# A change to a kernel

A Trainium2 kernel in raw Bass. Each change is traced through the code before it is run; then its result is given, and at the end why.

## The inputs

From the reference program:

~~~python
D_MODEL = 1024
BATCH = 1
SEQ = 512
DEPTH = 1
MEM_LEN = 256
RET_HEADS = 4
RET_HEAD_DIM = 128
RET_WIDTH = RET_HEADS * RET_HEAD_DIM
DIFF_HEADS = 4
DIFF_HALF_DIM = 64
DIFF_V_DIM = 2 * DIFF_HALF_DIM
DIFF_WIDTH = DIFF_HEADS * DIFF_V_DIM
MIX_WIDTH = RET_WIDTH + DIFF_WIDTH
IN_COLS = 4 * RET_WIDTH + 3 * DIFF_WIDTH
MEM_HEADS = 4
MEM_HEAD_DIM = D_MODEL // MEM_HEADS
D_FF = 2816
CHUNK = 128
Q_BLOCK = 128
EPS = 1e-6
NEG_BIG = -1e30
NEG_INF = -1e30
BIG = 1e30
NSA_HEADS = 16
NSA_GROUPS = 4
NSA_HPG = NSA_HEADS // NSA_GROUPS
NSA_DH = 64
NSA_SCALE = NSA_DH ** -0.5
CMP_BLOCK = 32
CMP_STRIDE = 16
CMP_HIDDEN = 128
SEL_BLOCK = 64
SEL_TOPK = 16
N_LOCAL_FORCED = 2
WINDOW = 512
SEL_QBLOCK = 32
WIN_QBLOCK = 128
ML_HEADS = 4
ML_DH = 128
ML_CHUNK = 64
CONV_WIDTH = 4
MEM_DH = 128
MEM_SCALE = MEM_DH ** -0.5
D_FF_2 = -(-8 * D_MODEL // (3 * 256)) * 256
N_BRANCH = 3
NSA_Q = NSA_HEADS * NSA_DH
NSA_KV = NSA_GROUPS * NSA_DH
ML_W = ML_HEADS * ML_DH
def setup_inputs(seed=0):
    out = dict(first_inputs(seed))
    for name, value in second_inputs(seed + 1).items():
        if name != "x":
            out[name + "_2"] = value
    return out
def setup_inputs(seed=0):
    import zlib
    import numpy as np
    out = dict(_drawn_inputs(seed))
    spreads = {}
    factors = {'norm_ffn1': 3.304,
     'ret_norm': 5.545,
     'diff_q_norm': 4.184,
     'diff_k_norm': 4.155,
     'diff_norm': 3.497,
     'norm_mem_q': 8.0,
     'norm_mem_kv': 8.0,
     'mem_q_norm': 8.0,
     'mem_k_norm': 8.0,
     'norm_ffn2': 6.054,
     'cmp_pe_k_2': 64.0,
     'ml_conv_b_2': 28.545,
     'g_mem_2': 5.377,
     'cmp_w1_k_2': 5.018,
     'cmp_w2_k_2': 5.064,
     'cmp_pe_v_2': 8.0,
     'ml_head_g_2': 8.0}
    for name, (base, spread) in spreads.items():
        noise = np.random.default_rng([zlib.crc32(name.encode()), seed]).standard_normal(out[name].shape)
        drawn = base * np.exp(spread * noise) if base else spread * noise
        out[name] = __import__('jax').numpy.asarray(drawn.astype(out[name].dtype))
    for name, factor in factors.items():
        out[name] = (out[name] * factor).astype(out[name].dtype)
    return out
~~~

## The kernel

This version passes the check below. Parts that the changes do not touch are left out, as marked.

~~~python
from contextlib import ExitStack, contextmanager
import numpy as np
import concourse.bass as bass
from concourse import mybir
F32 = mybir.dt.float32
F32R = mybir.dt.float32r
ACT = mybir.ActivationFunctionType
ALU = mybir.AluOpType
AX = mybir.AxisListType
P = 128
D = 1024
T = 512
M = 256
KD = D // P
# ... lines 15 to 17 left out
KF = FF // P
EPS = 1e-6
NEG = -1e30
HEADS = 4
CMP_L, CMP_S, CMP_N = 32, 16, 31
GROUPS = 4
# ... lines 24 to 33 left out
C_GATEB = C_HEAD + HEADS * C_HEADN
C_PE = C_GATEB + 8
NPAR = C_PE + CMP_L
# ... lines 37 to 52 left out
OUT_Z = dict(products=4, free0=2, free1=2, squares=4, sums=4)
ADD_Z = dict(stats=1, free3=1, rcp=1, rinv=1, dve=KD, xs=KD, squares=KD, sums=KD, cleared=1)
ADD_Z_LAST = dict(stats=1, free3=1, rcp=1, rinv=1, dve=KD, xs=KD)
MEM_NORM = dict(stats=1, free3=1, rcp=1, rinv=1, mems=1)
RET = dict(products=4, splits=4, highs=4, free0=2, free1=1, free2=1, strips=1, scores=4, free4=2, free5=2, outs=1, free7=1,
           stats=2, free3=2, sqs=1, rcp=1, rinv=1, dve=1, cats=1)
LAM = dict(stats=1, free3=1, dve=3)
DIFF = dict(products=3, splits=3, highs=3, free0=1, free1=1, free2=1, strips=1, stats=3, free3=3, sqs=3, rcp=3, rinv=3,
            scores=8, free4=4, free5=4, negmax=8, exps=8, dve=16, probs=4, turned=4, free6=4,
            outs=1, free7=1, cats=1)
MEM1 = dict(products=6, splits=2, highs=2, free0=2, free1=2, free2=1, stats=2, free3=2, sqs=2, rcp=2, rinv=2,
# ... lines 64 to 73 stand in the diff
          free5=2, outs=1, turned=1, free6=1, free7=1, sqs=1, stats=1, free3=1, rcp=1, rinv=1, cats=1)
MEM2 = dict(products=3, splits=1, highs=1, free0=1, free1=1, free2=1, scores=4, free4=2, free5=2, negmax=4, exps=4,
            dve=4, probs=4, turned=4, free6=4, outs=1, free7=1)
MERGE = dict(products=6, splits=3, highs=3, free0=3, free1=3, dve=2)
STREAM = [
    (KF // 2, FFN_UP, [8] * 4), (2, FFN_DOWN, [*DOWN] * 4),
# ... lines 80 to 86 stand in the diff
def slots_used(panels):
    return panels if panels <= SLOTS else RING
def slot_loads(events):
    panels = events.get("products", 0)
    return [(s, panels // slots_used(panels)) for s in range(slots_used(panels))] if panels else []
# ... lines 92 to 95 left out
    def at(self, name, more=0):
        value = self.base.get(name, 0) + more
        if self.turn is not None and self.events.get(name, 0):
            value = self.turn * self.events[name] + value
        return value
    def past(self, events, turns=1):
        for name, k in events.items():
            self.base[name] = self.base.get(name, 0) + k * turns
        for slot, k in slot_loads(events):
            self.base[f"loads{slot}"] = self.base.get(f"loads{slot}", 0) + k * turns
# ... lines 106 to 113 left out
def build(nc, xT, memT, mem2T, par, con, tab, headtab, w8, w6, w4, gatew, cmpw1, cmpw2, outT):
    with ExitStack() as ctx:
        def sb(name, *shape):
            return ctx.enter_context(nc.sbuf_tensor(name, [P, *shape], F32))
# ... lines 118 to 121 left out
        bank = [ctx.enter_context(nc.psum_tensor(f"bank{b}", [P, 512], F32)) for b in range(8)]
        x = sb("x", KD, T)
        hhi, hlo = sbr("hhi", KD, T), sbr("hlo", KD, T)
        hid = sb("hid", KF, T)
# ... lines 126 to 130 left out
        params = sb("params", NPAR)
# ... lines 132 to 134 left out
        w2 = sb("w2", P + 64)
# ... lines 136 to 138 left out
        silu = sb("silu", 3, T)
        qs = sb("qs", 2, T)
        ks = sb("ks", 2, T)
        vs = sb("vs", T)
        PT = sb("PT", TT, T)
        sc = sb("sc", 2, T)
        ex = sb("ex", 3, T)
        lanes = sb("lanes", 64)
        hp = sb("hp", 16)
        gates = sb("gates", TT, 48)
        ggate = sb("ggate", TT, 12)
# ... lines 150 to 157 stand in the diff
        o_sb = sb("o_sb", 2, T)
        big8 = big[:, :].rearrange("p (k t) -> p k t", k=KD)
        w1c = big[:, :].rearrange("p (l h) -> p l h", l=CMP_L)
        sq = sc
        xp = ex[:, :, :].rearrange("p a t -> p (a t)")[:, 0:2 * (T + 3)].rearrange("p (c t) -> p c t", c=2)
# ... lines 163 to 169 stand in the diff
        negmax, esum = lanes[:, 0:2], lanes[:, 4:7]
        nlam, dn_gain, rsm = lanes[:, 8:9], lanes[:, 9:10], lanes[:, 10:13]
        pebias = lanes[:, 14:16]
        le = lanes[:, 16:18]
        lprod = lanes[:, 18:20]
        maxs = lanes[:, 20:22]
        nought = lanes[:, 53:54]
# ... lines 177 to 185 left out
        twins = sem("key_twins_copied")
        stored = sem("stored")
        free = [sem(f"bank{b}_free") for b in range(8)]
        products = sem("panel_products")
        stats = sem("sums_over_partitions")
        scores = sem("scores_made")
        turned = sem("probs_turned")
        outs = sem("attention_out")
        gates_made = sem("gates_made")
# ... lines 195 to 199 left out
        probs = sem("probabilities")
# ... lines 201 to 204 left out
        dves = sem("vector_steps")
# ... lines 206 to 211 left out
        acts = sem("scalar_steps")
        sums = sem("square_sums")
        cleared = sem("sum_cleared")
        highs = sem("panel_high_parts")
        splits = sem("panels_split")
        heads = sem("head_tables")
        zeros_set = sem("zeros_set")
        block = ctx.enter_context(nc.Block())
        @block.sync
        def _(sp):
# ... lines 222 to 225 left out
            for phase, (turns, events, ktiles) in enumerate(STREAM):
# ... lines 227 to 229 left out
                if phase == 0:
                    for j in range(c):
                        sp.dma_start(slot[j][:, 0:8, :], w8[j]).then_inc(loaded[j], 16)
# ... lines 233 to 235 left out
                with n.turns(sp, turns - first, events) as i:
                    for j, k in enumerate(ktiles):
# ... lines 238 to 240 left out
                        src = source[k][bass.ds(at, 1)].rearrange("a p k c -> p (a k) c")
# ... lines 242 to 246 left out
            done = TOTAL["xs"] - KD
            for k in range(KD):
                sp.wait_ge(xs, done + k + 1)
                sp.dma_start(outT[k], x[:, k, :]).then_inc(stored, 16)
            sp.wait_ge(stored, 16 * KD)
# ... lines 252 to 258 stand in the diff
                pool.wait_ge(stats, n.at("stats", stat))
                pool.memset(ssum[:, :], 0.0).then_inc(cleared, 1)
            def add_square(k, parity, width=T):
                pool.wait_ge(squares, n.at("squares", k + 1))
                pool.wait_ge(sums, n.at("sums", k))
                pool.tensor_tensor(ssum[:, 0:width], ssum[:, 0:width], sq[:, parity, 0:width],
                                   ALU.add).then_inc(sums, 1)
            def sum_tiles(stat, width=T):
# ... lines 267 to 274 left out
            def split(nth, j, product=None):
                if product != "act":
                    pool.wait_ge(loaded[j], 16 * n.at(f"loads{j}", 1))
                    pool.wait_ge(products, n.at("products", product))
                w, (high, low) = slot[j][:, 0:KD, :], (parts[nth % 2][:, c, :, :] for c in range(2))
                if product != "act":
                    pool.tensor_tensor(high, w, nought.unsqueeze(2).to_broadcast([P, KD, P]), ALU.add).then_inc(highs, 1)
                pool.wait_ge(highs, n.at("highs", nth + 1))
                pool.tensor_tensor(low, w, high.bitcast(F32), ALU.subtract).then_inc(splits, 1)
            def split_turns(turns, events, panels, last=None, between=None):
                with n.turns(pool, turns, events) as i:
                    for nth, j in enumerate(panels):
                        split(nth, j, "act" if last is None else last[nth] if nth < 2 else panels[nth - 2] + 1)
                        if nth == 1 and between is not None:
                            between(i)
# ... lines 290 to 313 left out
            split_turns(HEADS, DIFF, range(3), (0, 0))
# ... lines 315 to 317 left out
            split_turns(HEADS, MEM1, (4, 5), (-1, 0))
            cleared_before_turns()
            sum_in_turns(2, OUT_X, 4)
            n.past(NORM)
            ffn(FFN_DOWN, True)
            sum_tiles(1)
# ... lines 324 to 335 stand in the diff
                pool.tensor_copy(hp[:, 12:16], acol[:, bass.ds(i, 1), :].rearrange("p a t -> p (a t)"))
                pool.tensor_copy(hp[:, 0:C_HEADN],
                                 params[:, bass.ds(C_HEAD + i * C_HEADN, C_HEADN)]).then_inc(heads, 1)
            split_turns(HEADS, ML, range(4), (0, 0), head_params)
            with n.turns(pool, HEADS, MEM2):
                split(0, 0, -1)
            split_turns(KD, MERGE, (0, 2, 4))
# ... lines 343 to 349 left out
        def _(pe):
            n = Counts()
            def panel(j, out, moving, stationary_tokens=False, k0=0, ks_=KD, start=True, stop=True, load=1):
                pe.wait_ge(loaded[j], 16 * n.at(f"loads{j}", load))
# ... lines 354 to 363 left out
            def h_panel(nth, out, stationary_tokens=False, ready=None):
                high, low = (parts[nth % 2][:, c, :, :] for c in range(2))
                pe.wait_ge(splits, n.at("splits", nth + 1))
                if stationary_tokens:
                    for t in range(TT):
                        tokens = slice(t * P, (t + 1) * P)
                        for k in range(KD):
                            pe.matmul(out(t), hhi[:, k, tokens], high[:, k, :], start=(k == 0), stop=False)
                            pe.matmul(out(t), hhi[:, k, tokens], low[:, k, :], start=False, stop=False)
                            mm = pe.matmul(out(t), hlo[:, k, tokens], high[:, k, :], start=False, stop=(k == KD - 1))
                else:
                    for k in range(KD):
                        if ready is not None:
                            pe.wait_ge(hhis, ready - KD + k + 1)
                        pe.matmul(out, high[:, k, :], hhi[:, k, :], start=(k == 0), stop=False)
                        pe.matmul(out, low[:, k, :], hhi[:, k, :], start=False, stop=False)
                    for k in range(KD):
                        if ready is not None:
                            pe.wait_ge(hlos, ready - KD + k + 1)
                        mm = pe.matmul(out, high[:, k, :], hlo[:, k, :], start=False, stop=(k == KD - 1))
                mm.then_inc(products, 1)
            def emptied(b, more=0):
                pe.wait_ge(free[b], n.at(f"free{b}", more))
            def stat(k, matrix, *sources):
                emptied(3, k)
                width = sources[0].shape[1]
# ... lines 390 to 392 left out
                mm.then_inc(stats, 1)
# ... lines 394 to 430 left out
            def turn_probs(k, tile, source, p):
                pe.wait_ge(probs, n.at("probs", p))
                emptied(6, k)
                for b in range(tile):
                    mm = pe.transpose(bank[6][:, b * P:(b + 1) * P], source[:, b * P:(b + 1) * P], ident)
                mm.then_inc(turned, 1)
# ... lines 437 to 449 left out
            with n.turns(pe, HEADS, RET):
# ... lines 451 to 468 left out
                mm.then_inc(outs, 1)
# ... lines 470 to 475 left out
            pe.matmul(bank[3][:, 0:2], ones[0:64, :], lprod[0:64, :], start=True, stop=True).then_inc(stats, 1)
            n.past(LAM)
            with n.turns(pe, HEADS, DIFF):
# ... lines 479 to 501 left out
                causal_out(bank[7], lambda j: vs[:, j * P:(j + 1) * P]).then_inc(outs, 1)
# ... lines 503 to 508 left out
            with n.turns(pe, HEADS, MEM1):
# ... lines 510 to 534 left out
                for c in range(2):
# ... lines 536 to 539 left out
                    mm.then_inc(outs, 1)
# ... lines 541 to 557 left out
            mm.then_inc(gates_made, 1)
# ... lines 559 to 563 left out
            mm.then_inc(stats, 1)
# ... lines 565 to 571 left out
            mm.then_inc(turned, 1)
            emptied(6, 1)
            emptied(3, 1)
            for t in range(TT):
                mm = pe.matmul(bank[3][:, 4 * t:4 * t + 4], rows[0:4, 0, t * P:(t + 1) * P], ident[0:4, 0:4],
# ... lines 577 to 615 stand in the diff
                            half = slice(64 * odd, 64 * odd + 64)
                            emptied(4 + odd, i)
                            for pair in range(2):
                                mm = pe.matmul(bank[4 + odd][:, pair * 32:pair * 32 + CMP_N],
                                               qs[half, pair, i * P:(i + 1) * P], kc2[half, :],
                                               start=True, stop=True)
# ... lines 622 to 628 stand in the diff
                for s in range(NJ + 3):
                    if s < NJ:
                        head, br, i = s // 8, s // 4 % 2, s % 4
                        half = slice(64 * (head % 2), 64 * (head % 2) + 64)
                        b = 4 + s % 2
                        emptied(b, 4 + s // 2)
                        pe.matmul(bank[b][:, 0:(i + 1) * P], qs[half, head // 2, i * P:(i + 1) * P],
# ... lines 636 to 642 stand in the diff
                        half = slice(64 * (head % 2), 64 * (head % 2) + 64)
                        mm = causal_out(bank[7][half, :], lambda j: vs[:, j * P + 64 * br:j * P + 64 * br + 64],
                                        start=False)
# ... lines 646 to 652 stand in the diff
                scores_of(s, [ident[0:4, s % 4:s % 4 + 1].to_broadcast([4, P])],
                          [rows[0:4, 1 if s < 4 else 3, :]], T)
            n.past(SPREAD)
            with n.turns(pe, HEADS, ML):
                emptied(0)
                h_panel(0, bank[0][:, :])
                emptied(1)
                h_panel(1, bank[1][:, :])
                emptied(0, 1)
                h_panel(2, bank[0][:, :])
# ... lines 663 to 668 left out
                for j in range(TT + 1):
                    if j < TT:
                        scores_of(j, [ks[:, 0, j * P:(j + 1) * P]], [qs[:, 0, j * P:T]], T - j * P)
                    if j >= 1:
# ... lines 673 to 676 left out
                        if j == TT:
                            mm.then_inc(outs, 1)
                        mm = pe.matmul(bank[6][:, a * P:T], ones, PT[:, a, a * P:T],
                                       start=(a == 0), stop=(j == TT))
                mm.then_inc(turned, 1)
# ... lines 682 to 684 left out
            with n.turns(pe, HEADS, MEM2):
# ... lines 686 to 704 left out
                mm.then_inc(outs, 1)
# ... lines 706 to 723 left out
        def _(act):
            n = Counts()
            act.dma_start(params[:, :], par).then_inc(params_loaded, 16)
# ... lines 727 to 731 left out
            act.dma_start(w1c[:, :, :], cmpw1).then_inc(cmp_loaded, 16)
            act.dma_start(w2[:, :], cmpw2).then_inc(cmp_loaded, 16)
# ... lines 734 to 740 left out
            def head_square(k, half, source, read):
                act.wait_ge(stats, n.at("stats", read))
                act.activation(sqh[:, half, 0:source.shape[1]], source, ACT.Square).then_inc(sqs, 1)
            def copy(out, source, b, scale=1.0):
                act.activation(out, source, ACT.Copy, scale=scale).then_inc(free[b], 1)
# ... lines 746 to 757 left out
            def high_part(nth, j, product, load=1):
                act.wait_ge(loaded[j], 16 * n.at(f"loads{j}", load))
                if product is not None:
                    act.wait_ge(products, n.at("products", product))
                act.activation(parts[nth % 2][:, 0, :, :], slot[j][:, 0:KD, :], ACT.Copy).then_inc(highs, 1)
            def norm(ffn=False):
                if ffn:
                    for u in range(2):
                        high_part(u, u, u - RING if n.base.get("products", 0) else None)
                root(0)
                for k in range(KD):
                    act.wait_ge(h32s, n.at("h32s", k + 1))
                    act.activation(hhi[:, k, :], h32[:, k, :], ACT.Copy).then_inc(hhis, 1)
                n.past(NORM)
            def ffn_up():
# ... lines 773 to 786 stand in the diff
                for k in range(KD):
                    square(k, k % 2, memh[:, k, :])
                n.past(SQUARES)
                ffn_up()
# ... lines 791 to 794 left out
            def exponential(k, width):
                act.wait_ge(negmaxs, n.at("negmax", k + 1))
                act.activation(ex[:, k % 3, 0:width], sc[:, k % 2, 0:width], ACT.Exp, bias=negmax[:, k % 2:k % 2 + 1],
                               accum_out=esum[:, k % 3:k % 3 + 1]).then_inc(exps, 1)
            def place_turned(k, i, blocks):
                act.wait_ge(turned, n.at("turned", k + 1))
                copy(PT[:, 0:blocks, i * P:(i + 1) * P],
                     bank[6][:, 0:blocks * P].rearrange("p (a b) -> p a b", a=blocks), 6)
# ... lines 803 to 809 left out
            def load_strip(i):
                act.wait_ge(cats, n.at("cats"))
                act.dma_start(strip[:, :], headtab[bass.ds(i, 1)].rearrange("a p t -> p (a t)")).then_inc(strips, 16)
            with n.turns(act, HEADS, RET) as i:
# ... lines 814 to 820 left out
                act.activation(silu[:, 0, :], bank[0][:, :], ACT.Silu).then_inc(free[0], 1)
                act.wait_ge(outs, n.at("outs", 1))
                copy(o_sb[:, 0, :], bank[7][:, :], 7)
                act.wait_ge(free[3], n.at("free3", 1))
                head_square(0, 0, o_sb[:, 1, :], 1)
                root(0)
            act.wait_ge(stats, n.at("stats", 1))
            act.activation(le, bank[3][:, 0:2], ACT.Exp).then_inc(free[3], 1)
            n.past(LAM)
            with n.turns(act, HEADS, DIFF) as i:
# ... lines 831 to 844 left out
                act.wait_ge(outs, n.at("outs", 1))
# ... lines 846 to 850 left out
            with n.turns(act, HEADS, MEM1) as i:
                for c in range(2):
                    act.wait_ge(products, n.at("products", c + 1))
                    act.wait_ge(stats, n.at("stats"))
# ... lines 855 to 859 left out
                for c in range(2):
                    act.wait_ge(products, n.at("products", c + 5))
                    act.wait_ge(stats, n.at("stats", 1))
# ... lines 863 to 870 left out
                for c in range(2):
                    act.wait_ge(outs, n.at("outs", c + 1))
# ... lines 873 to 884 left out
            act.wait_ge(gates_made, 1)
            g4 = bank[2][:, 0:TT * 56].rearrange("p (t c) -> p t c", t=TT)
            act.activation(gates[:, :, :], g4[:, :, 0:48], ACT.Sigmoid).then_inc(acts, 1)
            act.wait_ge(free[2], n.at("free2", 1))
            act.activation(lf[:, 3, :, :], ifp[:, :, 4:8], ACT.Abs).then_inc(acts, 1)
            act.wait_ge(acts, 2)
            act.activation(lf[:, 3, :, :], lf[:, 3, :, :], ACT.Exp, scale=-1.0).then_inc(acts, 1)
            act.wait_ge(acts, 3)
            act.activation(lf[:, 3, :, :], lf[:, 3, :, :], ACT.Ln, bias=1.0).then_inc(acts, 1)
# ... lines 894 to 905 stand in the diff
                copy(qs[:, 0, :], bank[0][:, :], 0, 64 ** -0.5)
# ... lines 907 to 928 stand in the diff
                        c4 = sc[:, s % 2, 0:P].rearrange("p (a b) -> p a b", a=4)[:, :, 0:CMP_N]
# ... lines 930 to 936 stand in the diff
                        act.wait_ge(negmaxs, n.at("negmax", s + 1))
                        width = (s % 4 + 1) * P
                        act.activation(ex[:, s % 3, 0:width], sc[:, s % 2, 0:width], ACT.Exp,
# ... lines 940 to 946 stand in the diff
                        copy(hid[:, bass.ds(i * 2 + pair, 1), :].rearrange("p a t -> p (a t)"), bank[7][:, :], 7)
                act.wait_ge(outs, n.at("outs", 2))
                copy(hid[:, bass.ds(i * 2 + 1, 1), :].rearrange("p a t -> p (a t)"), bank[7][:, :], 7)
            for s in range(8):
                act.wait_ge(scores, n.at("scores", s + 1))
                copy((negM if s < 4 else emb)[:, s % 4, :], bank[4 + s % 2][:, :], 4 + s % 2,
# ... lines 953 to 955 left out
            with n.turns(act, HEADS, ML):
                act.wait_ge(heads, n.at("heads", 1))
# ... lines 958 to 960 left out
                for c, dst in ((0, qs), (1, ks)):
                    act.wait_ge(dves, n.at("dve", 4 * c + 4))
                    act.activation(dst[:, 0, :], o_sb[:, c, :], ACT.Silu, bias=hp[:, 8 + c:9 + c]).then_inc(convs, 1)
# ... lines 964 to 968 left out
                for j in range(TT):
                    act.wait_ge(dves, n.at("dve", 9 + j))
                    act.activation(hid[:, 18 + j, 0:T - j * P], hid[:, 18 + j, 0:T - j * P], ACT.Exp).then_inc(exps, 1)
                act.wait_ge(turned, n.at("turned", 1))
                act.activation(var[:, :], bank[6][:, :], ACT.Abs).then_inc(free[6], 1)
                act.wait_ge(free[7], n.at("free7", 1))
                head_square(0, 0, o_sb[:, 0, :], 0)
                root(0)
            with n.turns(act, HEADS, MEM2) as i:
# ... lines 978 to 988 left out
                act.wait_ge(outs, n.at("outs", 1))
                copy(hid[:, bass.ds(i + 12, 1), :].rearrange("p a t -> p (a t)"), bank[7][:, :], 7)
            with n.turns(act, KD, MERGE):
                high_part(0, 0, -1)
                high_part(1, 2, -3)
                for j in range(3):
# ... lines 995 to 997 left out
                    act.wait_ge(free[1], n.at("free1", j) if j < 1 else n.at("free1", j - 1))
# ... lines 999 to 1013 left out
        def _(dve):
            n = Counts()
            def reciprocal_mean(k, r, scale, eps, width=T):
                dve.wait_ge(stats, n.at("stats", k + 1))
                dve.tensor_scalar(var[:, 0:width], bank[3][:, 0:width], scale, eps, ALU.mult, ALU.add).then_inc(free[3], 1)
                dve.wait_ge(free[3], n.at("free3", k + 1))
                dve.reciprocal(var[:, 0:width], var[:, 0:width]).then_inc(rcp, 1)
# ... lines 1021 to 1023 left out
            def apply_norm(g):
                for k in range(KD + 2):
                    if k < KD:
                        scaled(h32[:, k, :], x[:, k, :], params[:, g + k:g + k + 1]).then_inc(h32s, 1)
# ... lines 1028 to 1038 left out
            def ffn_up():
                with n.turns(dve, KF // 2, FFN_UP) as i:
                    for u in range(2):
                        dve.wait_ge(free[0], n.at("free0", u + 1))
# ... lines 1043 to 1045 left out
            def norm_memory(g):
                reciprocal_mean(0, 0, 1.0 / D, EPS, M)
                for k in range(KD):
                    last = scaled(memh[:, k, :], memh[:, k, :], params[:, g + k:g + k + 1], M)
                last.then_inc(mems, 1)
# ... lines 1051 to 1074 left out
            def normalise(k, width, gate=None, d_more=0, e_more=0):
# ... lines 1076 to 1079 left out
                if gate is None:
                    dve.tensor_scalar(e, e, rsm[:, k % 3:k % 3 + 1], None, ALU.mult).then_inc(probs, 1)
                else:
                    dve.tensor_scalar(e, e, rsm[:, k % 3:k % 3 + 1], gate, ALU.mult, ALU.mult).then_inc(probs, 1)
# ... lines 1084 to 1095 left out
            with n.turns(dve, HEADS, RET) as i:
                dve.wait_ge(products, n.at("products", 2))
                dve.tensor_copy(ks[:, 0, :], bank[1][:, :]).then_inc(free[1], 1)
# ... lines 1099 to 1104 left out
                dve.wait_ge(stats, n.at("stats", 1))
                dve.wait_ge(free[7], n.at("free7", 1))
# ... lines 1107 to 1109 left out
                scaled(o_sb[:, 1, :], o_sb[:, 1, :], params[:, C_RET:C_RET + 1]).then_inc(dves, 1)
                dve.wait_ge(dves, n.at("dve", 1))
                dve.wait_ge(free[0], n.at("free0", 2))
                dve.tensor_tensor(tile(hid, i), o_sb[:, 1, :], silu[:, 0, :], ALU.mult).then_inc(cats, 1)
            dve.tensor_tensor(lprod[0:64, :], params[0:64, C_LAM:C_LAM + 2], params[0:64, C_LAM + 2:C_LAM + 4],
                              ALU.mult).then_inc(dves, 1)
            dve.tensor_scalar(dn_gain, params[:, C_DN:C_DN + 1], 1.0 - LAM_INIT, None, ALU.mult).then_inc(dves, 1)
            dve.wait_ge(free[3], n.at("free3", 1))
# ... lines 1118 to 1120 left out
            with n.turns(dve, HEADS, DIFF) as i:
                reciprocal_mean(0, 0, 1.0, 64 * EPS)
                scaled(qs[:, 0, :], bank[0][:, :], params[:, C_DQ:C_DQ + 1]).then_inc(free[0], 1)
                reciprocal_mean(1, 1, 1.0 / 64, EPS)
                scaled(ks[:, 0, :], bank[1][:, :], params[:, C_DK:C_DK + 1]).then_inc(free[1], 1)
                dve.wait_ge(strips, 16 * n.at("strips", 1))
                for s in range(8 + 1):
                    if s < 8:
                        width = (s // 2 + 1) * P
                        masked_scores(s, width, strip[:, T - width:T])
                    if s >= 1:
                        a, row, m = s - 1, (s - 1) // 2, (s - 1) % 2
                        width = (row + 1) * P
# ... lines 1134 to 1139 left out
                        else:
                            dve.tensor_scalar(r, r, nlam, None, ALU.mult).then_inc(dves, 1)
                            dve.wait_ge(dves, n.at("dve", 2 * a + 2))
                            dve.scalar_tensor_tensor(o_sb[:, row % 2, 0:width], e, r, ex[:, (a - 1) % 3, 0:width],
                                                     ALU.mult, ALU.add).then_inc(probs, 1)
                reciprocal_mean(2, 2, 1.0 / P, EPS)
                scaled(tile(hid, i + HEADS), bank[7][:, :], dn_gain).then_inc(free[7], 1)
                dve.wait_ge(free[7], n.at("free7", 1))
# ... lines 1148 to 1150 left out
            with n.turns(dve, HEADS, MEM1):
                reciprocal_mean(0, 0, 1.0 / M, EPS, M)
                for c in range(2):
                    scaled(ks[:, c, 0:M], bank[c][:, 0:M], params[:, C_MK + c:C_MK + c + 1], M).then_inc(free[c], 1)
                reciprocal_mean(1, 1, 1.0, M * EPS)
                for c in range(2):
                    scaled(qs[:, c, :], bank[c][:, :], params[:, C_MQ + c:C_MQ + c + 1]).then_inc(free[c], 1)
# ... lines 1158 to 1169 left out
            for k in range(KD):
                scaled(x[:, k, :], x[:, k, :], params[:, G_OUT + k:G_OUT + k + 1]).then_inc(xs, 1)
            n.past(RESCALE)
            norm(G_PRE2)
            dve.wait_ge(acts, 1)
# ... lines 1175 to 1178 left out
            dve.wait_ge(free[2], n.at("free2", 1))
            dve.tensor_scalar(lf[:, 0, :, :], ifp[:, :, 4:8], 0.0, None, ALU.min).then_inc(dves, 1)
            dve.wait_ge(dves, n.at("dve", 1))
            dve.wait_ge(acts, 4)
            dve.tensor_tensor(lf[:, 1, :, :], lf[:, 0, :, :], lf[:, 3, :, :], ALU.subtract).then_inc(dves, 1)
            dve.tensor_tensor(lf[:, 2, :, :], lf[:, 3, :, :], lf[:, 0, :, :], ALU.subtract).then_inc(dves, 1)
            dve.wait_ge(turned, n.at("turned", 1))
            dve.tensor_copy(rows[0:4, 0, :], bank[6][0:4, :]).then_inc(free[6], 1)
            dve.wait_ge(free[6], n.at("free6", 1))
            dve.tensor_tensor_scan(rows[0:4, 1, :], rows[0:4, 0, :], rows[0:4, 0, :], 0.0, ALU.max,
                                   ALU.max).then_inc(dves, 1)
            dve.wait_ge(dves, n.at("dve", 4))
            dve.wait_ge(stats, n.at("stats", 1))
            dve.tensor_tensor(rows[0:4, 2, :], bank[3][0:4, :], rows[0:4, 1, :], ALU.add).then_inc(free[3], 1)
# ... lines 1193 to 1206 stand in the diff
                        c4 = sc[:, s % 2, 0:P].rearrange("p (a b) -> p a b", a=4)[:, :, 0:CMP_N]
                        add = tables[:, K_CADD + s * CMP_N:K_CADD + (s + 1) * CMP_N]
                        for odd in range(2):
                            dve.wait_ge(scores, n.at("scores", 2 * s + odd + 1))
                            dve.tensor_tensor(c4[:, odd::2, :],
                                              bank[4 + odd][:, 0:64].rearrange("p (a b) -> p a b", a=2)[:, :, 0:CMP_N],
                                              add.unsqueeze(1).to_broadcast([P, 2, CMP_N]),
# ... lines 1214 to 1219 left out
                        e4 = ex[:, s % 2, 0:P].rearrange("p (a b) -> p a b", a=4)[:, :, 0:CMP_N]
                        mul = tables[:, K_CMUL + s * CMP_N:K_CMUL + (s + 1) * CMP_N]
# ... lines 1222 to 1224 left out
                        dve.reciprocal(cgate, csum).then_inc(dves, 1)
                        dve.wait_ge(dves, n.at("dve", 5 * s + 3))
                        dve.tensor_tensor(cgate, cgate, ggate[:, s, 0::3], ALU.mult).then_inc(dves, 1)
                        dve.tensor_tensor(e4, e4, mul.unsqueeze(1).to_broadcast([P, 4, CMP_N]),
# ... lines 1229 to 1235 stand in the diff
                    if s < NJ:
                        width = (s % 4 + 1) * P
                        masked_scores(s, width, tables[:, K_CAUS + T - width:K_CAUS + T], 4, 8)
                    if s >= 1:
                        a = s - 1
                        head, br, row = a // 8, a // 4 % 2, a % 4
                        normalise(a, (row + 1) * P, ggate[:, row, head * 3 + 1 + br:head * 3 + 2 + br], 20, 4)
            n.past(SPREAD)
            dve.wait_ge(turned, n.at("turned"))
            dve.memset(xp[:, :, 0:3], 0.0).then_inc(pads, 1)
            with n.turns(dve, HEADS, ML) as i:
                dve.wait_ge(heads, n.at("heads", 1))
# ... lines 1248 to 1268 left out
                dve.wait_ge(free[6], n.at("free6", 1))
# ... lines 1270 to 1273 left out
                dve.wait_ge(outs, n.at("outs", 1))
                dve.tensor_tensor(o_sb[:, 0, :], bank[7][:, :], var[:, :], ALU.mult).then_inc(free[7], 1)
                reciprocal_mean(0, 0, 1.0 / P, EPS)
                scaled(o_sb[:, 1, :], o_sb[:, 0, :], hp[:, 10:11]).then_inc(dves, 1)
                dve.wait_ge(dves, n.at("dve", 15))
                dve.wait_ge(free[0], n.at("free0", 2))
                dve.tensor_tensor(tile(hid, i + 8), o_sb[:, 1, :], silu[:, 0, :], ALU.mult).then_inc(cats, 1)
# ... lines 1281 to 1286 left out
            with n.turns(dve, KD, MERGE) as i:
                for j in range(3):
                    dve.wait_ge(free[0], n.at("free0", j + 1))
                    dve.wait_ge(products, n.at("products", 2 * j + 2))
                    dve.tensor_tensor(ex[:, j, :], silu[:, j, :], bank[1][:, :], ALU.mult).then_inc(free[1], 1)
                    if j == 1:
                        dve.wait_ge(free[1], n.at("free1", 2))
                        dve.tensor_tensor(sc[:, 0, :], ex[:, 0, :], ex[:, 1, :], ALU.add).then_inc(dves, 1)
                dve.wait_ge(free[1], n.at("free1", 3))
                dve.wait_ge(dves, n.at("dve", 1))
                dve.tensor_tensor(tile(big8, i), sc[:, 0, :], ex[:, 2, :], ALU.add).then_inc(dves, 1)
            def add_z(z, g, events):
                reciprocal_mean(0, 0, 1.0 / D, EPS)
                for k in range(KD + 1):
                    if k < KD:
                        scaled(z[:, k, :], z[:, k, :], params[:, g + k:g + k + 1]).then_inc(dves, 1)
# ... lines 1303 to 1314 left out
TOTAL = {"xs": 1 + 2 * 8 + 2 * 8 + 8 + 8 + 8}
def _panels(np_, w, cols, k0=0, k1=None):
    w = w[k0:k1]
    a = w.reshape(w.shape[0] // P, P, w.shape[1])
    return [np_.ascontiguousarray(a[:, :, c].transpose(1, 0, 2)) for c in cols]
# ... lines 1320 to 1343 left out
def kernel(**inputs):
# ... lines 1345 to 1348 left out
    I = {k: _np.asarray(v) for k, v in inputs.items()}
    def W(name):
        return I[name][0]
    def cols(start, width=P):
        return slice(start, start + width)
    def two(a, b, width=64):
        return _np.r_[a:a + width, b:b + width]
    w8, w6, w4 = [], [], []
    def ffn(w1, w3, w2, off3=0):
# ... lines 1358 to 1366 left out
    win = W("w_in")
    for hd in range(HEADS):
        w8.extend(_panels(_np, win, [cols(b * 512 + hd * P) for b in range(4)]))
    for hd in range(HEADS):
        w8.extend(_panels(_np, win, [cols(2048 + b * 512 + hd * P) for b in range(3)]))
    w8.extend(_panels(_np, W("w_out"), [cols(m * P) for m in range(KD)]))
    for hd in range(HEADS):
        w8.extend(_panels(_np, W("mem_w_kv"), [cols(b * D + hd * M + c * P) for b in range(2) for c in range(2)]))
        w8.extend(_panels(_np, W("mem_w_q"), [cols(hd * M + c * P) for c in range(2)]))
    w8.extend(_panels(_np, W("mem_w_o"), [cols(m * P) for m in range(KD)]))
# ... lines 1377 to 1387 stand in the diff
    mq0 = o0 + 512
    gm0 = mq0 + 512
    for hd in range(HEADS):
        w8.extend(_panels(_np, win, [cols(ml0 + hd * P), cols(ml0 + 512 + hd * P), cols(o0 + hd * P),
                                     cols(ml0 + 1024 + hd * P)]))
    mkv = W("w_mem_kv_2")
    for hd in range(HEADS):
        w8.extend(_panels(_np, win, [cols(mq0 + hd * P)]))
        w8.extend(_panels(_np, mkv, [cols(hd * P), cols(512 + hd * P)]))
# ... lines 1397 to 1437 left out
~~~

## The check

Each version is built for the chip and then run in the instruction-level simulator with its race detector on. The run must end, and the outputs must be finite and agree with the reference within bounds. A version can fail by a data race, a semaphore race, a deadlock, NaN or inf, wrong values, a read of memory that it has not written, or a refusal by the build. The simulator fills memory that was never written with NaN and refuses most reads of bytes that still belong to an earlier tile.

## Change 1, to the kernel above

~~~diff
--- before.py
+++ after.py
@@ -64,10 +64,10 @@
             scores=4, free4=2, free5=2, negmax=4, exps=4, dve=4, probs=4, turned=4, free6=4,
             outs=2, free7=2)
 NJ = 32
-NSA_PRE = dict(stats=1, free3=1, turned=1, free6=1)
-NSA = dict(products=5, splits=5, highs=5, free0=2, free1=2, free2=1, heads=1, twins=1, stats=2, free3=2,
+CMP = dict(products=4, splits=4, highs=4, free0=2, free1=2, dve=2, acts=2, stats=2, free3=2, turned=2, free6=2)
+NSA = dict(products=4, splits=4, highs=4, free0=1, free1=1, free2=1, free3=1, heads=1, twins=1,
            scores=8 + NJ, free4=4 + NJ // 2, free5=4 + NJ // 2, cmps=4, negmax=NJ, exps=4 + NJ,
-           dve=20 + NJ, probs=4 + NJ, turned=2 + 4 + NJ, free6=2 + 4 + NJ, outs=2, free7=2)
+           dve=20 + NJ, probs=4 + NJ, turned=4 + NJ, free6=4 + NJ, outs=2, free7=2)
 GATES = dict(gates=1, acts=5, free2=1, dve=4, stats=2, free3=2, turned=1, free6=1)
 SPREAD = dict(scores=8, free4=4, free5=4)
 ML = dict(products=4, splits=4, highs=4, free0=2, free1=1, free2=1, heads=1, dve=15, convs=2, exps=4, scores=4, free4=2,
@@ -80,7 +80,7 @@
     (HEADS, RET, [8] * 4), (HEADS, DIFF, [8] * 3), (2, OUT_X, [8] * 4),
     (HEADS, MEM1, [8] * 6), (2, OUT_X, [8] * 4),
     (KF // 2, FFN_UP, [8] * 4), (2, FFN_DOWN, [*DOWN] * 4),
-    (GROUPS, NSA, [8] * 5), (HEADS, ML, [8] * 4), (HEADS, MEM2, [8] * 3),
+    (1, CMP, [8] * 4), (GROUPS, NSA, [8] * 4), (HEADS, ML, [8] * 4), (HEADS, MEM2, [8] * 3),
     (KD, MERGE, [8, 8, 8, 4, 8, 4]), (2, OUT_Z, [8] * 4),
     (KF // 2, FFN_UP, [8] * 4), (2, FFN_DOWN_Z, [*DOWN] * 4),
 ]
@@ -150,8 +150,6 @@
         ifp = sb("ifp", TT, 8)
         lf = sb("lf", 4, TT, 4)
         acol = sb("acol", HEADS, TT)
-        hidk = sb("hidk", CMP_N)
-        hidv = sb("hidv", 4, 32)
         kc2 = sb("kc2", CMP_N)
         vb = sb("vb", 2, P)
         pc = sb("pc", 4, 32)
@@ -163,7 +161,12 @@
         h32 = hid[:, 8:16, :]
         strip = hid[:, 19, :]
         sqh = silu[:, 1:3, :]
-        kvc, PTc = o_sb[:, 0, :], o_sb[:, 1, :]
+        PTc = o_sb[:, 1, :]
+        kvc = hid[:, 8:13, :]
+        kc_all = hid[:, 15, 0:GROUPS * CMP_N]
+        hidk = hid[:, 13, 0:GROUPS * CMP_N]
+        hidv = hid[:, 14, :].rearrange("p (g a b) -> p g a b", g=GROUPS, a=4)
+        vb_all = hid[:, 16:18, :].rearrange("p a (b c) -> p (a b) c", c=2 * P)
         rows = hid[:, 18:22, :]
         negM, emb = big8[:, 0:HEADS, :], big8[:, HEADS:2 * HEADS, :]
         ident, ones, blocks64 = consts[:, K_ID:K_ID + P], consts[:, K_ONE:K_ONE + P], consts[:, K_BLK:K_BLK + P]
@@ -252,7 +255,7 @@
         @block.gpsimd
         def _(pool):
             n = Counts()
-            for z in (pc[:, :, :], hidv[:, :, :], vb[:, :, :], nought):
+            for z in (pc[:, :, :], nought):
                 last = pool.memset(z, 0.0)
             last.then_inc(zeros_set, 1)
             def clear_sum(stat):
@@ -324,12 +327,20 @@
             n.past(RESCALE)
             n.past(NORM)
             n.past(GATES)
-            n.past(NSA_PRE)
+            for j in range(4):
+                split(j, j, j - 1 if j >= 2 else 0)
+            n.past(CMP)
+            pool.wait_ge(free[3], n.at("free3"))
+            pool.wait_ge(free[6], n.at("free6"))
             def group_gates(i):
+                pool.wait_ge(outs, n.at("outs"))
                 pool.wait_ge(probs, n.at("probs"))
                 pool.wait_ge(acts, n.at("acts"))
+                pool.tensor_copy(kc2[:, :], kc_all.rearrange("p (g b) -> p g b", g=GROUPS)[:, bass.ds(i, 1), :].rearrange("p a b -> p (a b)"))
+                pool.tensor_copy(vb[:, :, :].rearrange("p a b -> p (a b)"),
+                                 vb_all[:, bass.ds(i, 1), :].rearrange("p a b -> p (a b)"))
                 pool.tensor_copy(ggate[:, :, :], gates[:, :, bass.ds(i * 12, 12)]).then_inc(heads, 1)
-            split_turns(GROUPS, NSA, range(5), (0, -1), group_gates)
+            split_turns(GROUPS, NSA, range(4), (-1, 0), group_gates)
             n.past(SPREAD)
             def head_params(i):
                 pool.wait_ge(cats, n.at("cats"))
@@ -577,39 +588,40 @@
                                start=True, stop=True)
             mm.then_inc(stats, 1)
             n.past(GATES)
+            for g in range(GROUPS):
+                emptied(g % 2, g // 2)
+                h_panel(g, bank[g % 2][:, :])
+            emptied(0, 2)
+            emptied(1, 2)
+            pe.wait_ge(dves, n.at("dve", 1))
+            width = (GROUPS + 1) * CMP_N
             for row, b, done in ((slice(0, 64), 3, stats), (slice(64, P), 6, turned)):
                 emptied(b)
                 for l in range(CMP_L):
-                    mm = pe.matmul(bank[b][:, 0:1], w1c[row, l, :], params[row, C_PE + l:C_PE + l + 1],
+                    mm = pe.matmul(bank[b][:, 0:width].rearrange("p (g b) -> p g b", b=CMP_N), w1c[row, l, :],
+                                   kvc[row, :, l:l + CMP_S * (CMP_N - 1) + 1:CMP_S],
                                    start=(l == 0), stop=(l == CMP_L - 1))
                 mm.then_inc(done, 1)
-            n.past(NSA_PRE)
+            emptied(3, 1)
+            pe.matmul(bank[3][:, 0:GROUPS * CMP_N], w2[:, 0:P], hidk, start=True, stop=True).then_inc(stats, 1)
+            emptied(6, 1)
+            for g in range(GROUPS):
+                mm = pe.matmul(bank[6][:, 64 * g:64 * (g + 1)], hidv[:, g, :, :].rearrange("p a b -> p (a b)"),
+                               w2[:, P:P + 64], start=True, stop=True)
+            mm.then_inc(turned, 1)
+            n.past(CMP)
             with n.turns(pe, GROUPS, NSA):
                 emptied(0)
                 h_panel(0, bank[0][:, :])
                 emptied(1)
                 h_panel(1, bank[1][:, :])
+                emptied(3)
+                h_panel(2, bank[3][:, :])
+                emptied(2)
+                h_panel(3, lambda t: bank[2][:, t * P:(t + 1) * P], True)
                 emptied(0, 1)
-                h_panel(2, bank[0][:, :])
                 emptied(1, 1)
-                h_panel(3, bank[1][:, :])
-                emptied(2)
-                h_panel(4, lambda t: bank[2][:, t * P:(t + 1) * P], True)
-                emptied(0, 2)
-                for row, b, done in ((slice(0, 64), 3, stats), (slice(64, P), 6, turned)):
-                    emptied(b)
-                    for l in range(CMP_L):
-                        mm = pe.matmul(bank[b][:, 0:CMP_N], w1c[row, l, :],
-                                       kvc[row, l:l + CMP_S * (CMP_N - 1) + 1:CMP_S],
-                                       start=(l == 0), stop=(l == CMP_L - 1))
-                    mm.then_inc(done, 1)
-                emptied(3, 1)
-                pe.matmul(bank[3][:, 0:CMP_N], w2[:, 0:P], hidk[:, :], start=True, stop=True).then_inc(stats, 1)
-                emptied(6, 1)
-                pe.matmul(bank[6][:, 0:64], hidv[:, :, :].rearrange("p a b -> p (a b)"), w2[:, P:P + 64],
-                          start=True, stop=True).then_inc(turned, 1)
-                emptied(3, 2)
-                emptied(6, 2)
+                pe.wait_ge(heads, n.at("heads", 1))
                 for i in range(TT + 1):
                     if i < TT:
                         for odd in range(2):
@@ -622,7 +634,7 @@
                             mm.then_inc(scores, 1)
                     if i >= 1:
                         pe.wait_ge(probs, n.at("probs", i))
-                        emptied(6, 1 + i)
+                        emptied(6, i - 1)
                         pe.transpose(bank[6][:, 0:P], pc[:, :, :].rearrange("p a b -> p (a b)"), ident).then_inc(turned, 1)
                 pe.wait_ge(twins, 32 * n.at("twins", 1))
                 emptied(2, 1)
@@ -636,7 +648,7 @@
                                   ks[half, br, 0:(i + 1) * P], start=True, stop=True).then_inc(scores, 1)
                     if s >= 3 and (s - 3) % 4 == 3:
                         head, br = (s - 3) // 8, (s - 3) // 4 % 2
-                        emptied(6, 6 + s - 2)
+                        emptied(6, 4 + s - 2)
                         if head % 2 == 0 and br == 0:
                             emptied(7, head // 2)
                             pe.matmul(bank[7][:, :], vb[:, head // 2, :], PTc, start=True, stop=True)
@@ -646,7 +658,7 @@
                         if head % 2 == 1 and br == 1:
                             mm.then_inc(outs, 1)
                     if 2 <= s < NJ + 2:
-                        turn_probs(6 + s - 2, (s - 2) % 4 + 1, ex[:, (s - 2) % 3, :], 4 + s - 1)
+                        turn_probs(4 + s - 2, (s - 2) % 4 + 1, ex[:, (s - 2) % 3, :], 4 + s - 1)
             pe.wait_ge(dves, n.at("dve"))
             pe.wait_ge(acts, n.at("acts"))
             for s in range(8):
@@ -773,14 +785,16 @@
                 for last in (False, True):
                     with n.turns(act, 1 if last else KF // 2 - 1, FFN_UP):
                         for u in range(2):
+                            if u == 0:
+                                high_part(2, 2, 1)
+                            elif not last:
+                                high_part(4, 0, 3, load=2)
                             act.wait_ge(products, n.at("products", 2 * u + 1))
                             act.wait_ge(free[1], n.at("free1", u - 1) if u else n.at("free1"))
                             act.activation(silu[:, u, :], bank[0][:, :], ACT.Silu).then_inc(free[0], 1)
                             if u == 0:
-                                high_part(2, 2, 1)
                                 high_part(3, 3, 2)
                             elif not last:
-                                high_part(4, 0, 3, load=2)
                                 high_part(5, 1, 4, load=2)
             def ffn_of_memory(loads):
                 act.wait_ge(mem_loaded, 16 * loads)
@@ -894,12 +908,25 @@
             act.wait_ge(free[3], n.at("free3", 1))
             act.activation(rows[0:4, 3, :], rows[0:4, 2, :], ACT.Exp, scale=-1.0).then_inc(acts, 1)
             n.past(GATES)
+            for g in range(GROUPS):
+                act.wait_ge(products, n.at("products", g + 1))
+                copy(kvc[:, g, :], bank[g % 2][:, :], g % 2)
+            all_n, bias_at = GROUPS * CMP_N, GROUPS * CMP_N
             act.wait_ge(stats, n.at("stats", 1))
-            copy(pebias[:, 0:1], bank[3][:, 0:1], 3)
+            act.activation(pebias[:, 0:1], bank[3][:, bias_at:bias_at + 1], ACT.Copy).then_inc(acts, 1)
+            act.wait_ge(acts, n.at("acts", 1))
+            act.activation(hidk, bank[3][:, 0:all_n], ACT.Silu, bias=pebias[:, 0:1]).then_inc(free[3], 1)
             act.wait_ge(turned, n.at("turned", 1))
-            copy(pebias[:, 1:2], bank[6][:, 0:1], 6)
-            n.past(NSA_PRE)
-            act.wait_ge(free[6], n.at("free6"))
+            act.activation(pebias[:, 1:2], bank[6][:, bias_at:bias_at + 1], ACT.Copy).then_inc(acts, 1)
+            act.wait_ge(acts, n.at("acts", 2))
+            act.wait_ge(dves, n.at("dve", 2))
+            for a in range(4):
+                mm = act.activation(hidv[:, :, a, 0:CMP_N], bank[6][:, 0:all_n].rearrange("p (g b) -> p g b", g=GROUPS),
+                                    ACT.Silu, bias=pebias[:, 1:2])
+            mm.then_inc(free[6], 1)
+            act.wait_ge(stats, n.at("stats", 2))
+            copy(kc_all, bank[3][:, 0:all_n], 3)
+            n.past(CMP)
             act.wait_ge(zeros_set, 1)
             with n.turns(act, GROUPS, NSA) as i:
                 act.wait_ge(products, n.at("products", 1))
@@ -907,22 +934,13 @@
                 act.wait_ge(products, n.at("products", 2))
                 copy(qs[:, 1, :], bank[1][:, :], 1, 64 ** -0.5)
                 act.wait_ge(products, n.at("products", 3))
-                copy(kvc, bank[0][:, :], 0)
-                act.wait_ge(products, n.at("products", 4))
-                act.activation(ks[0:64, 0, :], bank[1][0:64, :], ACT.Copy)
-                copy(ks[64:P, 1, :], bank[1][64:P, :], 1)
-                act.wait_ge(free[1], n.at("free1", 2))
+                act.activation(ks[0:64, 0, :], bank[3][0:64, :], ACT.Copy)
+                copy(ks[64:P, 1, :], bank[3][64:P, :], 3)
+                act.wait_ge(free[3], n.at("free3", 1))
                 act.dma_start(ks[64:P, 0, :], ks[0:64, 0, :]).then_inc(twins, 16)
                 act.dma_start(ks[0:64, 1, :], ks[64:P, 1, :]).then_inc(twins, 16)
-                act.wait_ge(products, n.at("products", 5))
+                act.wait_ge(products, n.at("products", 4))
                 copy(vs[:, :], bank[2][:, :], 2)
-                act.wait_ge(stats, n.at("stats", 1))
-                act.activation(hidk[:, :], bank[3][:, 0:CMP_N], ACT.Silu, bias=pebias[:, 0:1]).then_inc(free[3], 1)
-                act.wait_ge(turned, n.at("turned", 1))
-                act.activation(hidv[:, :, 0:CMP_N], bank[6][:, 0:CMP_N].unsqueeze(1).to_broadcast([P, 4, CMP_N]),
-                               ACT.Silu, bias=pebias[:, 1:2]).then_inc(free[6], 1)
-                act.wait_ge(stats, n.at("stats", 2))
-                copy(kc2[:, :], bank[3][:, 0:CMP_N], 3)
                 for s in range(TT + 1):
                     if s < TT:
                         act.wait_ge(cmps, n.at("cmps", s + 1))
@@ -930,7 +948,7 @@
                         e4 = ex[:, s % 2, 0:P].rearrange("p (a b) -> p a b", a=4)[:, :, 0:CMP_N]
                         act.activation(e4, c4, ACT.Exp).then_inc(exps, 1)
                     if s >= 1:
-                        act.wait_ge(turned, n.at("turned", 2 + s))
+                        act.wait_ge(turned, n.at("turned", s))
                         copy(PTc[:, (s - 1) * P:s * P], bank[6][:, 0:P], 6)
                 for s in range(NJ + 2):
                     if s < NJ:
@@ -940,7 +958,7 @@
                                        bias=negmax[:, s % 2:s % 2 + 1],
                                        accum_out=esum[:, s % 3:s % 3 + 1]).then_inc(exps, 1)
                     if s >= 2:
-                        place_turned(6 + s - 2, (s - 2) % 4, (s - 2) % 4 + 1)
+                        place_turned(4 + s - 2, (s - 2) % 4, (s - 2) % 4 + 1)
                     if s >= 3 and (s - 3) % 16 == 15:
                         pair = (s - 3) // 16
                         act.wait_ge(outs, n.at("outs", pair + 1))
@@ -1193,14 +1211,19 @@
             dve.wait_ge(stats, n.at("stats", 2))
             dve.tensor_copy(acol[:, :, :], bank[3][:, 0:16].rearrange("p (t h) -> p h t", t=TT)).then_inc(free[3], 1)
             n.past(GATES)
-            n.past(NSA_PRE)
-            dve.wait_ge(zeros_set, 1)
+            dve.wait_ge(gates_made, 1)
+            dve.tensor_copy(kvc[:, GROUPS, 0:CMP_L], params[:, C_PE:C_PE + CMP_L]).then_inc(dves, 1)
+            dve.memset(vb_all, 0.0)
+            dve.memset(hidv, 0.0).then_inc(dves, 1)
+            dve.wait_ge(dves, n.at("dve", 2))
+            dve.wait_ge(turned, n.at("turned", 2))
+            for a in range(4):
+                rows_a, at = slice(32 * a, 32 * a + 32), a // 2 * P + 64 * (a % 2)
+                last = dve.tensor_copy(vb_all[rows_a, :, at:at + 64],
+                                       bank[6][rows_a, 0:GROUPS * 64].rearrange("p (g b) -> p g b", g=GROUPS))
+            last.then_inc(free[6], 1)
+            n.past(CMP)
             with n.turns(dve, GROUPS, NSA):
-                dve.wait_ge(turned, n.at("turned", 2))
-                for a in range(4):
-                    rows_a = slice(32 * a, 32 * a + 32)
-                    last = dve.tensor_copy(vb[rows_a, a // 2, 64 * (a % 2):64 * (a % 2) + 64], bank[6][rows_a, 0:64])
-                last.then_inc(free[6], 1)
                 dve.wait_ge(heads, n.at("heads", 1))
                 for s in range(TT + 1):
                     if s < TT:
@@ -1229,7 +1252,7 @@
                                           ALU.mult).then_inc(dves, 1)
                         dve.wait_ge(dves, n.at("dve", 5 * s + 5))
                         if s >= 1:
-                            dve.wait_ge(turned, n.at("turned", 2 + s))
+                            dve.wait_ge(turned, n.at("turned", s))
                         dve.tensor_tensor(pc[:, :, 0:CMP_N], e4, cgate.unsqueeze(2).to_broadcast([P, 4, CMP_N]),
                                           ALU.mult).then_inc(probs, 1)
                 for s in range(NJ + 1):
@@ -1377,11 +1400,12 @@
     ffn(W("ffn2_w1"), W("ffn2_w3"), W("ffn2_w2"))
     win = W("w_in_2")
     kv0 = 1024
+    def kv(b, g):
+        return kv0 + b * 256 + g * 64
+    w8.extend(_panels(_np, win, [two(kv(0, g), kv(1, g)) for g in range(GROUPS)]))
     for g in range(GROUPS):
-        def kv(b):
-            return kv0 + b * 256 + g * 64
-        w8.extend(_panels(_np, win, [cols(g * 256), cols(g * 256 + P), two(kv(0), kv(1)), two(kv(2), kv(4)),
-                                     two(kv(3), kv(5))]))
+        w8.extend(_panels(_np, win, [cols(g * 256), cols(g * 256 + P), two(kv(2, g), kv(4, g)),
+                                     two(kv(3, g), kv(5, g))]))
     ml0 = 1024 + 1536 + 48
     if0 = ml0 + 1536
     o0 = if0 + 8
~~~

### Trace

**Step 1, the diff in order.**
- Count tables: new `CMP` replaces `NSA_PRE`. `NSA` drops to 4 panels, with `free3=1`, `turned=4+NJ`, `free6=4+NJ`, no stats.
- `STREAM`: one turn of 4 panels is put before 4 turns of 4.
- Buffers: `hidk`, `hidv` leave their own space. `kvc`=hid 8–12, `hidk`=13, `hidv`=14, `kc_all`=15, `vb_all`=16–17.
- Pool: memsets of `hidv` and `vb` go; CMP splits, waits on free3/free6/outs, and copies to `kc2` and `vb` come.
- PE: CMP block on banks 0, 1, 3, 6; the NSA key panel moves to bank 3; bank 6 indices drop by 2.
- Act: FFN order of `high_part`; CMP block; NSA indices.
- DVE: CMP block; `zeros_set` wait removed; index change.
- Host: panel order of `w8`.

**Step 2, CMP counts.** PE makes 4 products. Act copies with `copy(kvc[:, g, :], bank[g % 2][:, :], g % 2)`: free0=2, free1=2. PE stats: conv and `w2`, 2. Turned: conv and the four-group product, 2. free3: `hidk` Silu and the `kc_all` copy, 2. free6: last `hidv` Silu and last `vb_all` copy, 2. acts: two `pebias` copies. dves: the PE-row copy and the `hidv` memset, 2. All agree with `CMP`.

**Step 3, CMP panels.** Pool product arguments are 0, 0, 1, 2. parts[0] is rewritten for j=2 after product 1, parts[1] for j=3 after product 2. PE: g=0 `emptied(0,0)`, g=1 `emptied(1,0)`, g=2 `emptied(0,1)`, g=3 `emptied(1,1)`; then `emptied(0,2)` and `emptied(1,2)` put all four `kvc` copies before the convolution.

**Step 4, does hid 8–12 still hold live `h32`?** Both Act and DVE have passed `gates_made` ≥ 1 before their first write there, so a gate product reading `h32` is finished. Act has also waited for `free[3]` from the DVE step that made `rows[..., 2]`, late in DVE's stream. The hlo code is in lines left out. Act's `kvc` writes moreover wait for products made from hlo.

**Step 5, the bias column.** The moving operand is `kvc[row, :, l:l + 481:16]`, shape [64, 5, 31]. In group 4 only columns 0–31 are new. At b=0 it reads column l, so output column 124 is the sum over l of w1[l]·pe[l], and `bias_at` is 124. Are columns 32–511 of tile 12 unwritten? They hold old `h32[:, 4, :]`, finite; outputs 125–154 are never read. Width 155 fits a bank. `pe.wait_ge(dves, n.at("dve", 1))` covers the copy.

**Step 6, bank 3 and bank 6 through CMP.** Rows 0–63 go to bank 3 and 64–127 to bank 6, so the two row tiles never share a bank. Act reads column 124, waits on acts, then Silu increments free3; `emptied(3, 1)` holds the second product until then. For bank 6, Act also waits dves 2, so the zeros of `hidv` come first, and Silu fills 0:31 of each 32. `emptied(6, 1)` follows the fourth Silu on a strict FIFO. The four 64-column products each start in disjoint columns; the start flag clears bits and not data in the Trainium skill's PSUM page, and none accumulates further, so earlier columns keep their values.

**Step 7, `vb_all`.** Offsets for a=0..3 are 0, 64, 128, 192, the flattened form of the old `vb[rows_a, a // 2, 64 * (a % 2)]`. Source and destination start at the same partition 32a. `dve.wait_ge(dves, n.at("dve", 2))` orders the memset before. Tiles 16–17 split as 2×2 groups of 256, and (a b) merges, strides 512 and 256. Row 31 of each block is zero from `hidv`.

**Step 8, Pool copies.** Turn 0: `free[3]` at the full CMP count means `kc_all` landed; `free[6]` likewise for `vb_all`. Can another increment meet these? The next free3/free6 increments follow these same accesses, so no. Turn i waits outs at 2i: all PE reads of `vb` and `kc2` in the earlier turn precede the second outs. PE waits `heads` before the first score. Is `heads` on the third copy enough? Each Q7 core serves its own partitions in order, and an instruction is complete only when all cores finish. Deadlock? outs of turn i−1 needs no Pool work of turn i, so the wait ends.

**Step 9, NSA splits.** `(-1, 0)`: at turn i, product 4i−1 is panel 2 of the earlier turn, the last reader of parts[0]; 4i covers panel 3 and parts[1]. Turn 0 sees CMP's panels 2 and 3 in the same way.

**Step 10, NSA banks.** `emptied(3)` in turn 0 waits for the `kc_all` copy. In later turns it waits for the previous `ks` copy, one free3 a turn, which `n.at("free3", 1)` also guards before the twin DMAs. `emptied(0,1)`, `emptied(1,1)` cover `qs`. free0=free1=1 match.

**Step 11, bank 6 indices.** Transposes i=1..4 wait free6 0..3 and give turned 1..4; Act waits s=1..4; DVE waits `turned` s before rewriting `pc`. `turn_probs(4)` at s=2 waits free6 4 and gives turned 5; `place_turned(4)` waits 5. At s=6 PE waits 8, four placed tiles. At s=34 it waits 36 = 4+NJ. Turn total 36 both ways.

**Step 12, removed waits.** DVE loses `zeros_set`, which guarded Pool's memset of `pc`. DVE still waits `heads`, incremented by a later Pool instruction, before its first `pc` write. The old in-turn `turned` 2 wait also protected `sc` and `pc`. Now scores 1 needs Act's `qs` copies, which follow Act's previous reads of `sc`, and `heads` needs outs, which follows the last `pc` transpose.

**Step 13, lifetimes.** NSA results go to hid 0–7. `rows` is 18–21. ML writes 8–11 and 18–21 later, MEM2 12–15. `kc_all` and `vb_all` are last read in turn 3. `pe.wait_ge(acts, n.at("acts"))` sees 7 after `past(CMP)`.

**Step 14, FFN reorder.** `high_part(2, 2, 1)` waits product 1, also the next wait of Silu. `high_part(4, 0, 3, load=2)` waits product 3, the same value Silu u=1 waits for, and needs the slot 0 reload; that reload's exact wait is left out. Product 3 means parts[0] is free. No PE step before product 3 needs the postponed Silu.

**Step 15, streaming.** Host order gives four kv panels, then q, q, ks, vs for each group, matching PE. The one-turn form of `n.turns` on `sp` and the slot waits are left out; Act already runs a one-turn case.

**Step 16, weighing.** No fault follows from the printed lines. The riskiest access is Pool's rewrite of `vb` and `kc2` while PE may still use them, closed by `pool.wait_ge(outs, n.at("outs"))` and PE's `heads` wait. The residual risk is in the omitted streaming lines. The forecast is a pass.

Verdict before the run: it passes the check (chance of passing: 84 in 100).

### Result

The version passed the check.

## Why change 1 passed

A near version failed with a data race:

~~~text
RaceCondition: Single-core race (core 0)
READ(hid) without proper synchronization with prior op WRITE(hid) which is DVE instruction #625, but this READ is only synchronized with DVE instructions through #624.
Prior Instruction I-7814 : DVE Memset out=[dt.float32@hid_set+8192:[[11264, 128], [1, 1024]]] mode=Const constant=0 
Current Instruction I-1643 :  PL TensorCopy out=[dt.float32@vb_set:[[256, 128], [1, 256]]] in=[dt.float32@hid_set:R[Pool_tmp_1650][[11264, 128], [1, 256]]] 
~~~

From that version to this one:

~~~diff
--- before.py
+++ after.py
@@ -331,4 +331,6 @@
                 split(j, j, j - 1 if j >= 2 else 0)
             n.past(CMP)
+            pool.wait_ge(free[3], n.at("free3"))
+            pool.wait_ge(free[6], n.at("free6"))
             def group_gates(i):
                 pool.wait_ge(outs, n.at("outs"))
~~~

The weak point is turn 0 of `group_gates`, where Pool copies `vb_all` and `kc_all`, which other engines have just written. `pool.wait_ge(free[6], n.at("free6"))`, after `n.past(CMP)`, includes both CMP increments of bank 6: Act's last `hidv` Silu, then DVE's `last.then_inc(free[6], 1)` on the fourth `vb_all` copy. DVE made those copies after `dve.wait_ge(dves, n.at("dve", 2))`, whose increment sits on the `hidv` memset, behind `dve.memset(vb_all, 0.0)` on the same queue. `pool.wait_ge(free[3], n.at("free3"))` includes Act's copy into `kc_all`.

The near version lacks exactly these two waits. Its message names the DVE Memset at float offset 8192 = 16 × 512, width 1024, which is `vb_all`, and Pool's TensorCopy into `vb`. The read was synchronized only through DVE #624, while the memset is #625. The remaining waits on `outs`, `probs` and `acts` are not raised by the DVE steps on `vb_all`. The two `acts` of CMP are the `pebias` copies, before Act's `kc_all` copy, so that pair was likely open too; no run shows it.

The rule that a cross-engine read needs a wait covering the write comes from the message, and the Trainium skill's page on the architecture agrees.

On a chip. No chip run of this version is shown, and a pass in the simulator leaves that open.

The trace in hindsight. Step 8 decided it: "`free[3]` at the full CMP count means `kc_all` landed; `free[6]` likewise for `vb_all`". The near run lacks both waits, so it shows the need for neither one separately. The memset it names would be covered by either wait, since Act passes `act.wait_ge(dves, n.at("dve", 2))` before its `kc_all` copy; by the printed code only `free[6]` also covers the four DVE copies into `vb_all`. Step 16 ranks as riskiest the later rewrite of `vb` and `kc2`, closed by `outs` and `heads`; the near run broke at the first read of `vb_all`, which step 8 had already closed. Steps 14 and 15 rested on left-out lines (the slot 0 reload, PE's FFN waits, the one-turn form on `sp`), and step 4 left the hlo code open; the pass settles these in the simulator only.

To carry over. When per-turn work is hoisted into one block whose results another engine copies inside the loop, check that this engine's first-turn waits include the last increment after each producer's write; waits that protect reuse in later turns do not cover it.
